# A change to a kernel

A Trainium2 kernel in Tile for eight cores. Each change is traced through the code before it is run; then its result is given, and at the end why.

## The inputs

From the reference program:

~~~python
D_MODEL = 1024
BATCH = 1
SEQ = 1024
DEPTH = 2
N_MIXERS = 2
N_SSM_LAYERS = (DEPTH + 1) // 2
N_ATT_LAYERS = DEPTH // 2
SSM_WIDTH = D_MODEL // 2
SSM_CH = 16
SSM_GROUPS = SSM_WIDTH // SSM_CH
SSM_STATE = 64
DT_MIN, DT_MAX = 1e-3, 1e-1
HEAD_DIM = 64
N_HEADS = D_MODEL // HEAD_DIM
N_KV_HEADS = N_HEADS // 4
KV_GROUP = N_HEADS // N_KV_HEADS
IDX_HEADS = max(4, D_MODEL // 128)
IDX_DIM = 64
TOPK_MAX = 256
Q_BLOCK = 128
ROPE_THETA = 10000.0
ATT_SPLITS = (N_HEADS * HEAD_DIM, N_KV_HEADS * HEAD_DIM, N_KV_HEADS * HEAD_DIM,
              IDX_HEADS * IDX_DIM, IDX_DIM, IDX_HEADS)
ATT_IN_COLS = sum(ATT_SPLITS)
D_FF = 4 * D_MODEL
NORM_EPS = 1e-6
kernel_name = "hybrid_s5_dsa_sandwich_trunk"
_drawn_inputs = setup_float32
def setup_float32(seed: int = 0) -> dict:
    key = jax.random.key(0)
    ks = jax.random.split(key, 20)
    nA, nB = N_SSM_LAYERS, N_ATT_LAYERS
    G, P, C, E = SSM_GROUPS, SSM_STATE, SSM_CH, SSM_WIDTH
    nrm = lambda k, shape, fan: jax.random.normal(k, shape, jnp.float32) * (fan ** -0.5)
    x = jax.random.normal(ks[0], (BATCH, SEQ, D_MODEL), jnp.float32)
    norm_g = 1.0 + 0.01 * jax.random.normal(ks[1], (DEPTH, 4, D_MODEL), jnp.float32)
    mlp_w1 = nrm(ks[2], (DEPTH, D_MODEL, D_FF), D_MODEL)
    mlp_w2 = nrm(ks[3], (DEPTH, D_FF, D_MODEL), D_FF)
    ssm_w_in = nrm(ks[4], (nA, D_MODEL, E), D_MODEL)
    n_idx = jnp.arange(P, dtype=jnp.float32)
    ssm_lam_re = -0.5 + 0.01 * jax.random.normal(ks[5], (nA, G, P), jnp.float32)
    ssm_lam_im = math.pi * n_idx[None, None, :] + 0.01 * jax.random.normal(ks[6], (nA, G, P), jnp.float32)
    ssm_log_dt = jax.random.uniform(ks[7], (nA, G), jnp.float32, math.log(DT_MIN), math.log(DT_MAX))
    ssm_b_re = nrm(ks[8], (nA, G, P, C), 2 * C)
    ssm_b_im = nrm(ks[9], (nA, G, P, C), 2 * C)
    ssm_c_re = nrm(ks[10], (nA, G, C, P), 2 * P)
    ssm_c_im = nrm(ks[11], (nA, G, C, P), 2 * P)
    ssm_d = jax.random.normal(ks[12], (nA, G, C), jnp.float32)
    ssm_w_glu = nrm(ks[13], (nA, E, E), E)
    ssm_w_out = nrm(ks[14], (nA, E, D_MODEL), E)
    att_w_in = nrm(ks[15], (nB, D_MODEL, ATT_IN_COLS), D_MODEL)
    att_w_out = nrm(ks[16], (nB, N_HEADS * HEAD_DIM, D_MODEL), N_HEADS * HEAD_DIM)
    return {"x": x, "norm_g": norm_g, "mlp_w1": mlp_w1, "mlp_w2": mlp_w2,
            "ssm_w_in": ssm_w_in, "ssm_lam_re": ssm_lam_re, "ssm_lam_im": ssm_lam_im,
            "ssm_log_dt": ssm_log_dt, "ssm_b_re": ssm_b_re, "ssm_b_im": ssm_b_im,
            "ssm_c_re": ssm_c_re, "ssm_c_im": ssm_c_im, "ssm_d": ssm_d,
            "ssm_w_glu": ssm_w_glu, "ssm_w_out": ssm_w_out,
            "att_w_in": att_w_in, "att_w_out": att_w_out}
def setup_float32(seed=0):
    import zlib
    import numpy as np
    out = dict(_drawn_inputs(seed))
    spreads = {}
    factors = {'ssm_lam_re': 200.0,
     'ssm_log_dt': 15.11,
     'ssm_b_re': 21.777,
     'ssm_b_im': 22.9,
     'ssm_c_re': 22.105,
     'ssm_c_im': 21.893,
     'ssm_lam_im': 6.196}
    for name, (base, spread) in spreads.items():
        noise = np.random.default_rng([zlib.crc32(name.encode()), seed]).standard_normal(out[name].shape)
        drawn = base * np.exp(spread * noise) if base else spread * noise
        out[name] = __import__('jax').numpy.asarray(drawn.astype(out[name].dtype))
    for name, factor in factors.items():
        out[name] = (out[name] * factor).astype(out[name].dtype)
    return out
def setup_inputs():
    return {k: jnp.asarray(v).astype(jnp.bfloat16) for k, v in setup_float32(0).items()}
~~~

## The kernel

This version passes the check below. Parts that the changes do not touch are left out, as marked.

~~~python
import math
from statistics import NormalDist
import numpy as np
import ml_dtypes
import concourse.bass as bass
import concourse.tile as tile
from concourse import mybir
BF = mybir.dt.bfloat16
F32 = mybir.dt.float32
AF = mybir.ActivationFunctionType
ALU = mybir.AluOpType
AX = mybir.AxisListType
S8 = ("core_a", "core_b", "hbm")
EPS = 1e-6
BIG = 1.0e30
MAGIC = 12582912.0
NPASS = 5
QMAX = (0.5, 0.2, 0.1)
def input_shard_spec():
    return {}
def _tables():
    bf = ml_dtypes.bfloat16
    j = np.arange(128)
    half = 32
    inv = 10000.0 ** (-np.arange(half, dtype=np.float64) * 2.0 / 64)
    rope = np.zeros((8, 128, 128), np.float32)
    row = np.zeros((8, 128, 8), np.float32)
    caus = np.zeros((8, 128, 1024), np.float32)
    pick = np.zeros((8, 128, 20), np.float32)
    kk = np.arange(1024)
    tkey = 8 * ((kk // 128) * 16 + kk % 16) + (kk % 128) // 16
    for r in range(8):
        t = 8 * j + r
        ang = t[:, None] * inv[None]
        pick[r, 16 * r + np.arange(16), np.arange(16)] = 1.0
        pick[r, 8 * np.arange(4) + r, 16 + np.arange(4)] = 1.0
        rope[r, :, 0:32] = np.cos(ang)
        rope[r, :, 32:64] = np.cos(ang)
        rope[r, :, 64:96] = -np.sin(ang)
        rope[r, :, 96:128] = np.sin(ang)
        n = (t + 1).astype(np.float64)
        row[r, :, 0] = 1.0 / n
        keep = n > 256.5
        z = np.array([NormalDist().inv_cdf(1.0 - 248.0 / v) if v > 256.5 else 0.0 for v in n])
        row[r, :, 1] = z
        row[r, :, 2] = 1.0 / (n * np.exp(-z * z / 2) / math.sqrt(2 * math.pi))
        row[r, :, 3] = np.where(keep, np.sqrt(256.0 / np.maximum(n - 256.0, 1)) * 1.001, 0.0)
        row[r, :, 4] = np.where(keep, 1.0, 0.0)
        row[r, :, 5] = np.where(keep, 0.0, -1.0e28)
# ... lines 50 to 52 left out
def kernel(tc, ins, outs):
# ... lines 54 to 64 left out
    V, GP, SC, PE = nc.vector, nc.gpsimd, nc.scalar, nc.tensor
    es = ExitStack()
    with es:
        cst = es.enter_context(tc.sbuf_pool(name="cst", bufs=1))
# ... lines 69 to 71 left out
        sm = es.enter_context(tc.sbuf_pool(name="sm", bufs=3))
# ... lines 73 to 77 left out
        def mm_tile(name="mmt"):
            return ps_mm.tile([128, 512], F32, name=name, tag="mm")
        def tr_tile(name="trt"):
            return ps_tr.tile([128, 1024], BF, name=name, tag="tr")
        def bigps(name="big"):
            return [ps_big.tile([128, 512], F32, name=f"{name}{i}", tag=f"big{i}") for i in range(2)]
        def s1t(name):
            return sm.tile([128, 1], F32, name=name, tag=name)
        ld = nc.sync.dma_start
        pl = nc.scalar.dma_start
        pid = nc.sync.partition_id()
        pida = nc.scalar.partition_id()
        pidg = nc.gpsimd.partition_id()
        def mine(name, pat, p):
            return ins[name][0].rearrange(pat, s=8)[bass.ds(p, 1)]
        x_sb = act.tile([128, 1024], BF, name="x_sb")
        ld(out=x_sb[:], in_=ins["x"][0].rearrange("(j r) d -> r j d", r=8)[bass.ds(pid, 1), :, :].rearrange("o j d -> (o j) d"))
        eye = cst.tile([128, 128], BF, name="eye")
        ld(out=eye[:], in_=eye_d[:, :])
        gnat = cst.tile([64, 128], BF, name="gnat")
        ld(out=gnat[:], in_=ins["norm_g"].rearrange("l i (k p) -> (l i k) p", p=128))
        pick = cst.tile([128, 20], BF, name="pick")
        pl(out=pick[:], in_=pick_d[bass.ds(pida, 1), :, :].rearrange("o j d -> (o j) d"))
        lnat = cst.tile([32, 2, 2, 64], BF, name="lnat")
        pl(out=lnat[:, 0], in_=ins["ssm_lam_re"][0].unsqueeze(1).to_broadcast([32, 2, 64]))
        pl(out=lnat[:, 1], in_=ins["ssm_lam_im"][0].unsqueeze(1).to_broadcast([32, 2, 64]))
        ldt = cst.tile([128, 4], BF, name="ldt")
        pl(out=ldt[:], in_=mine("ssm_log_dt", "(m s) -> s m", pida)[0].partition_broadcast(128))
        cnat = sp.tile([128, 4, 3, 64], BF, name="cnat")
# ... lines 107 to 112 left out
        bst = cst.tile([128, 4, 16], BF, name="bst")
        bsw = cst.tile([128, 4, 16], BF, name="bsw")
# ... lines 115 to 122 left out
        drow = cst.tile([128, 64], BF, name="drow")
        gl(out=drow[:].rearrange("p (m c) -> p m c", m=4), in_=mine("ssm_d", "(m s) c -> s m c", pidg)[0].partition_broadcast(128))
        w_blocks = {}
        def wload(key, src, shape, gate=None, pool=None):
            t = (pool or wp).tile([128, 4096], BF, name="wblk", tag="w")
            n = 1
            for s in shape[1:]:
                n *= s
            v = t[:, 0:n].rearrange("p (a b) -> p a b", a=shape[1])
            if gate is not None:
                GP.tensor_copy(t[0:1, 0:1], gate)
            ld(out=v, in_=src)
            w_blocks[key] = v
            return v
        w_in = wload("ssm_in", ins["ssm_w_in"][0].rearrange("(k p) n -> p k n", p=128), [128, 8, 512])
        qt = cst.tile([128, 161], F32, name="qt")
        ld(out=qt[:], in_=q_d[0].partition_broadcast(128))
        w_glu = sp.tile([128, 4, 512], BF, name="w_glu")
        w_so = sp.tile([128, 4, 1024], BF, name="w_so")
        ld(out=w_glu[:], in_=ins["ssm_w_glu"][0].rearrange("(m p) n -> p m n", p=128))
        grow = {}
        for gi in ((0, 1), (0, 3), (1, 1), (1, 3)):
            grow[gi] = cst.tile([128, 1024], BF, name=f"g{gi[0]}{gi[1]}")
        g4 = cst.tile([4, 1024], BF, name="g4")
        ld(out=g4[:], in_=ins["norm_g"].rearrange("l (a b) d -> b (l a) d", b=2)[1])
        ld(out=w_so[:], in_=ins["ssm_w_out"][0].rearrange("(m p) n -> p m n", p=128))
        row = cst.tile([128, 8], F32, name="row")
        rope = cst.tile([128, 128], BF, name="rope")
        caus = cst.tile([128, 1024], BF, name="caus")
        mhalf = cst.tile([128, 1], F32, name="mhalf")
        GP.memset(mhalf[:], -0.5)
        epst = cst.tile([128, 1], F32, name="epst")
        GP.memset(epst[:], EPS)
        sgn = cst.tile([128, 1], F32, name="sgn")
        GP.memset(sgn[0:64], -1.0)
        GP.memset(sgn[64:128], 1.0)
        nsgn = cst.tile([128, 1], F32, name="nsgn")
        GP.memset(nsgn[0:64], 1.0)
        GP.memset(nsgn[64:128], -1.0)
        Bpad = sp.tile([128, 4, 15, 16], BF, name="Bpad")
        GP.memset(Bpad[:], 0.0)
        XC = sp.tile([128, 4, 128], BF, name="XC")
        XS = sp.tile([128, 4, 128], BF, name="XS")
        GP.memset(XC[:, :, 0:1], 0.0)
        GP.memset(XS[:, :, 0:1], 0.0)
        u_send = sp.tile([128, 4, 128], BF, name="u_send")
        u_all = act.tile([128, 4, 128], BF, name="u_all")
        z_send = sp.tile([128, 4, 128], BF, name="z_send")
        z_all = act.tile([128, 4, 128], BF, name="z_all")
        ki_send = act.tile([64, 128], BF, name="ki_send")
        ki_all = act.tile([128, 8, 128], BF, name="ki_all")
        GP.memset(ki_all[64:128], 0.0)
        k_send = act.tile([64, 512], BF, name="k_send")
        k_all = act.tile([64, 8, 512], BF, name="k_all")
        v_send = act.tile([128, 256], BF, name="v_send")
        v_all = act.tile([128, 8, 256], BF, name="v_all")
        dp = es.enter_context(tc.tile_pool(name="dp", bufs=1, space=bass.MemoryType.DRAM))
        o_all = dp.tile([8, 128, 1024], BF, name="o_all")
        cc = es.enter_context(tc.collective(
            replica_groups=G8,
            shared_outs=[u_all[:], z_all[:], ki_all[0:64], k_all[:], v_all[:], o_all[:]], sems=6))
        s_u, s_z, s_ki, s_k, s_v, s_o = cc.sems
        def rsqrt(dst, src):
            GP.tensor_tensor(dst, src, mhalf[:], ALU.pow)
        def warm(n, rhs):
            wt = mm_tile("warm")
            for _ in range(n):
                PE.matmul(wt[:, 0:512], lhsT=eye[:], rhs=rhs, start=True, stop=True)
        gps = tr_tile("gps")
        PE.transpose(gps[:, 0:64], gnat[:], eye[0:64, 0:64])
        gT = cst.tile([128, 64], F32, name="gT")
        V.tensor_copy(gT[:], gps[:, 0:64])
        def g_evac(hT, tp, gi, hh, eng):
            if eng == "v":
                V.tensor_tensor(
                    hT[hh][:], tp[:, 0:512].rearrange("p (k t) -> p k t", k=4),
                    gT[:, 8 * gi + 4 * hh:8 * gi + 4 * hh + 4].unsqueeze(2).to_broadcast([128, 4, 128]), ALU.mult)
            else:
                for k in range(4):
                    c = 8 * gi + 4 * hh + k
                    last_evac[0] = SC.activation(hT[hh][:, k, :], tp[:, 128 * k:128 * k + 128], AF.Copy, scale=gT[:, c:c + 1])
        last_evac = [None]
        def transp(hb, gi):
            hT = [act.tile([128, 4, 128], BF, name=f"hT{i}", tag=f"hT{i}") for i in range(2)]
            for hh in range(2):
                tp = tr_tile()
                for k in range(4):
                    PE.transpose(tp[:, 128 * k:128 * k + 128], hb[hh][:, 128 * k:128 * k + 128], eye[:])
                g_evac(hT, tp, gi, hh, "a" if hh == 0 else "v")
            return hT
        def g_row(gi):
            i = 2 * gi[0] + gi[1] // 2
            for hh in range(2):
                t = mm_tile("growp")
                PE.matmul(t[:], lhsT=eye[0:4, i:i + 1].to_broadcast([4, 128]), rhs=g4[:, 512 * hh:512 * hh + 512], start=True, stop=True)
                SC.copy(grow[gi][:, 512 * hh:512 * hh + 512], t[:])
        def post_norm(ps, h_in, gi, eps_t=None, last=False):
            g = grow[gi]
            gp = [wk.tile([128, 512], F32, name=f"gp{hh}", bufs=1) for hh in range(2)]
            junk = [wk.tile([128, 512], BF, name="pjunk") for hh in range(2)]
            ss = [s1t(f"pss{hh}") for hh in range(2)]
            e = eps_t if eps_t is not None else epst
            b = s1t("pb")
            r = s1t("pr")
            SC.activation(junk[0][:], ps[0][:], AF.Square, accum_out=ss[0][:])
            V.tensor_tensor(gp[0][:], ps[0][:], g[:, 0:512], ALU.mult)
            V.scalar_tensor_tensor(b[:], ss[0][:], 1.0 / 1024, e[:], ALU.mult, ALU.add)
            SC.activation(junk[1][:], ps[1][:], AF.Square, accum_out=ss[1][:])
            bi = V.scalar_tensor_tensor(b[:], ss[1][:], 1.0 / 1024, b[:], ALU.mult, ALU.add)
            rsqrt(r[:], b[:])
            with tc.issue_after(bi.ins):
                V.tensor_tensor(gp[1][:], ps[1][:], g[:, 512:1024], ALU.mult)
            hb = []
            for hh in range(2):
                sl = slice(512 * hh, 512 * hh + 512)
                t = act.tile([128, 512], BF, name=f"hb{hh}", tag=f"hb{hh}")
                V.scalar_tensor_tensor(t[:], gp[hh][:], r[:, 0:1], h_in[:, sl], ALU.mult, ALU.add)
                hb.append(t)
            if last:
                return hb
            warm(10, junk[0][:])
            h = act.tile([128, 1024], F32, name="h", tag="h", bufs=2)
            def make_h():
                for hh in range(2):
                    sl = slice(512 * hh, 512 * hh + 512)
                    V.scalar_tensor_tensor(h[:, sl], gp[hh][:], r[:, 0:1], h_in[:, sl], ALU.mult, ALU.add)
            return hb, h, make_h
        def ms_of(hb, after=None):
            s = []
            for hh in range(2):
                junk = wk.tile([128, 512], BF, name="junk")
                t = s1t(f"mss{hh}")
                if after is not None:
                    with tc.issue_after(after.ins):
                        SC.activation(junk[:], hb[hh], AF.Square, accum_out=t[:])
                else:
                    SC.activation(junk[:], hb[hh], AF.Square, accum_out=t[:])
                s.append(t)
            m = s1t("mtot")
            V.tensor_tensor(m[:], s[0][:], s[1][:], ALU.add)
            return m
# ... lines 264 to 270 left out
        dt = cst.tile([128, 4], F32, name="dt")
        SC.activation(dt[:], ldt[:], AF.Exp)
        lri = cst.tile([128, 8], F32, name="lri")
        V.tensor_copy(lri[:], p1[:, 0:8])
        lr, li = lri[:, 0:4], lri[:, 4:8]
        lrdt = cst.tile([128, 4], F32, name="lrdt")
        th = cst.tile([128, 4], F32, name="th")
# ... lines 278 to 281 left out
        n1 = cst.tile([128, 4], F32, name="n1")
        th1 = cst.tile([128, 4], F32, name="th1")
# ... lines 284 to 287 left out
        Cst = sp.tile([128, 4, 16], F32, name="Cst")
        Csw = sp.tile([128, 4, 16], F32, name="Csw")
        def angles(q0, nq, nm):
            phi = sp.tile([128, 4, nq], F32, name="phi" + nm)
            t2 = sp.tile([128, 4, nq], F32, name="t2" + nm)
            sn = sp.tile([128, 4, nq], F32, name="sn" + nm)
            cs = sp.tile([128, 4, nq], F32, name="cs" + nm)
# ... lines 295 to 302 left out
            return t2, sn, cs
        def finish_cos(t2, cs, eng):
            eng.tensor_tensor(t2[:], t2[:], t2[:], ALU.mult)
            eng.tensor_scalar(cs[:], t2[:], -2.0, 1.0, ALU.mult, ALU.add)
        mg = sp.tile([128, 4, 17], F32, name="mg")
# ... lines 308 to 312 left out
        PR = sp.tile([128, 4, 17], F32, name="PR")
        PI = sp.tile([128, 4, 17], F32, name="PI")
# ... lines 315 to 322 left out
        xn = [sp.tile([128, 512], BF, name=f"xn{i}") for i in range(2)]
# ... lines 324 to 332 left out
        inc = cc.remote_dma_broadcast_einops(u_all[:], u_send[:], remote_sem=s_u, rearrange="R (S c) m j -> S (R c) m j")
        cc.wait_inc(s_u, inc, acquire=[u_all[:]])
        den = cst.tile([128, 4], F32, name="den")
        ta = cst.tile([128, 4], F32, name="ta")
        tc_ = cst.tile([128, 4], F32, name="tc_")
        td = cst.tile([128, 4], F32, name="td")
        nr = cst.tile([128, 4], F32, name="nr")
        fr = cst.tile([128, 4], F32, name="fr")
        fi = cst.tile([128, 4], F32, name="fi")
# ... lines 342 to 355 left out
        sfi = cst.tile([128, 4], F32, name="sfi")
        sfr = cst.tile([128, 4], F32, name="sfr")
        V.tensor_scalar(sfi[:], fi[:], sgn[:, 0:1], None, ALU.mult)
        V.tensor_scalar(sfr[:], fr[:], sgn[:, 0:1], None, ALU.mult)
        def bc(v, n):
            return v.unsqueeze(2).to_broadcast([128, 4, n])
        Bb = sp.tile([128, 4, 16], F32, name="Bb")
        Bs = sp.tile([128, 4, 16], F32, name="Bs")
        tb = sp.tile([128, 4, 16], F32, name="tb")
        tb2 = sp.tile([128, 4, 16], F32, name="tb2")
# ... lines 366 to 374 left out
        def combo(dst, P1, V1, P2, V2, a, b, op, nm):
            n = b - a
            w1 = sp.tile([128, 4, n, 16], F32, name="tw1" + nm, tag="tw1", bufs=2)
            w2 = sp.tile([128, 4, n, 16], F32, name="tw2" + nm, tag="tw2", bufs=2)
            def p_(P):
                return P[:, :, a:b].unsqueeze(3).to_broadcast([128, 4, n, 16])
            def v_(X):
                return X[:].unsqueeze(2).to_broadcast([128, 4, n, 16])
            V.tensor_tensor(w1[:], p_(P1), v_(V1), ALU.mult)
            GP.tensor_tensor(w2[:], p_(P2), v_(V2), ALU.mult)
            V.tensor_tensor(dst, w1[:], w2[:], op)
        Wst = sp.tile([128, 4, 128], BF, name="Wst")
        W2 = sp.tile([128, 4, 128], BF, name="W2")
        CA = sp.tile([128, 4, 9, 16], BF, name="CA")
        CA2 = sp.tile([128, 4, 8, 16], BF, name="CA2")
# ... lines 390 to 392 left out
        WT = sp.tile([128, 1024], BF, name="WT")
# ... lines 394 to 411 left out
        dec = sp.tile([128, 4, 128], F32, name="dec")
        GP.tensor_copy(dec[:], mg[:, :, 8:9].to_broadcast([128, 4, 128]))
        GP.memset(dec[:, :, 0:1], 0.0)
        D = sp.tile([128, 4, 128], F32, name="Dm")
        D2 = sp.tile([128, 4, 128], F32, name="Dm2")
# ... lines 417 to 419 left out
        wst = sp.tile([128, 4, 128], F32, name="wst")
# ... lines 421 to 433 left out
        eyd = sp.tile([128, 4, 8, 16], BF, name="eyd")
        GP.tensor_tensor(eyd[:], eye[:].rearrange("p (t c) -> p t c", c=16).unsqueeze(1).to_broadcast([128, 4, 8, 16]),
                         drow[:].rearrange("p (m c) -> p m c", m=4).unsqueeze(2).to_broadcast([128, 4, 8, 16]), ALU.mult)
        MT = sp.tile([128, 4, 128], BF, name="MT")
# ... lines 438 to 445 left out
        inc = cc.remote_dma_broadcast_einops(z_all[:], z_send[:], remote_sem=s_z, rearrange="R (S c) m j -> S (R c) m j")
        cc.wait_inc(s_z, inc, acquire=[z_all[:]])
        warm(9, z_send[:].rearrange("p m k -> p (m k)"))
        glps = mm_tile("glps")
# ... lines 450 to 453 left out
        sg = sp.tile([128, 512], BF, name="sg")
        SC.activation(sg[:], glps[:], AF.Sigmoid)
        zg = sp.tile([128, 512], BF, name="zg")
        V.tensor_tensor(zg[:], sg[:], z_all[:].rearrange("p m j -> p (m j)"), ALU.mult)
        mix = bigps("mix")
        for nh in range(2):
            for m in range(4):
                PE.matmul(mix[nh][:], lhsT=zg[:, 128 * m:128 * m + 128],
                          rhs=w_so[:, m, 512 * nh:512 * nh + 512], start=(m == 0), stop=(m == 3))
        h1b, h1, mk1 = post_norm(mix, x_sb, (0, 1))
        ssm_es.close()
        def gated(t, gate):
            GP.tensor_copy(t[0:1, 0:1], gate)
        def late_loads():
            for t, d_ in ((row, row_d), (rope, rope_d), (caus, caus_d)):
                gated(t, z_all[0:1, 0, 0:1])
                ld(out=t[:], in_=d_[bass.ds(pid, 1), :, :].rearrange("o j d -> (o j) d"))
        def mlp(l, hb, gi, gates, mk, wp2=None):
            w1 = ins["mlp_w1"][l].rearrange("(k p) n -> p k n", p=128)
            w2 = ins["mlp_w2"][l].rearrange("(k p) n -> p k n", p=128)
            b1 = [wload(("w1", l, i), w1[:, :, 512 * i:512 * i + 512], [128, 8, 512], gates.get(i)) for i in range(8)]
            b2 = [wload(("w2", l, i), w2[:, 4 * i:4 * i + 4, :], [128, 4, 1024], gates.get(8 + i), wp2 if i < 6 else None) for i in range(8)]
            if l == 0:
                late_loads()
            hT = transp(hb, gi)
            m = ms_of([hb[0][:], hb[1][:]], last_evac[0])
            me = s1t("me")
            V.tensor_scalar(me[:], m[:], 1.0 / 1024, EPS, ALU.mult, ALU.add)
            e2 = s1t("e2")
            V.scalar_tensor_tensor(e2[:], me[:], EPS, me[:], ALU.mult, ALU.mult)
            mes = ExitStack()
            mp = mes.enter_context(tc.sbuf_pool(name=f"mp{l}", bufs=1))
            aT = [mp.tile([128, 4, 128], BF, name=f"aT{i}") for i in range(8)]
            for i in range(8):
                ps = mm_tile("m1")
                for mm in range(4):
                    for k in range(8):
                        PE.matmul(ps[:, 128 * mm:128 * mm + 128], lhsT=b1[i][:, k, 128 * mm:128 * mm + 128],
                                  rhs=hT[k // 4][:, k % 4, :], start=(k == 0), stop=(k == 7))
                rl = wk.tile([128, 512], F32, name="rl")
                SC.activation(rl[:], ps[:], AF.Relu)
                V.tensor_tensor(aT[i][:].rearrange("p a t -> p (a t)"), rl[:], rl[:], ALU.mult)
            mk()
            ff = bigps("ff")
            order = [(k, nh) for k in range(28) for nh in range(2)] + [(k, nh) for nh in range(2) for k in range(28, 32)]
            for k, nh in order:
                PE.matmul(ff[nh][:], lhsT=aT[k // 4][:, k % 4, :],
                          rhs=b2[k // 4][:, k % 4, 512 * nh:512 * nh + 512], start=(k == 0), stop=(k == 31))
            mes.close()
            return ff, e2
        g_row((0, 3))
        g_row((1, 1))
        g_row((1, 3))
        zg_ = z_all[0:1, 0, 0:1]
        ug_ = u_all[0:1, 0, 0:1]
        g_u = {0: w_so[0:1, 0, 0:1], 1: ug_, 2: ug_}
        g_u.update({i: zg_ for i in range(3, 8)})
        w2_es = ExitStack()
        wp2 = w2_es.enter_context(tc.sbuf_pool(name="wp2", bufs=6))
        ff, e2 = mlp(0, h1b, 2, g_u, mk1, wp2)
        w2_es.close()
        h2b, h2, mk2 = post_norm(ff, h1, (0, 3), eps_t=e2)
        aw = ins["att_w_in"][0].rearrange("(k p) n -> p k n", p=128)
        w_ki = cst.tile([128, 8, 72], BF, name="w_ki")
        gated(w_ki[:, 0], zg_)
        ld(out=w_ki[:], in_=aw[:, :, 2048:2120])
        w_qi = wload("qi", aw[:, :, 1536:2048], [128, 8, 512])
        w_kv = wload("kv", aw[:, :, 1024:1536], [128, 8, 512])
        w_q = [wload(("q", i), aw[:, :, 512 * i:512 * i + 512], [128, 8, 512]) for i in range(2)]
        ao = ins["att_w_out"][0].rearrange("(k p) n -> p k n", p=128)
        w_o = [wload(("o", i), ao[:, 4 * i:4 * i + 4, :], [128, 4, 1024]) for i in range(2)]
        hT = transp(h2b, 4)
        hm = ms_of([h2b[0][:], h2b[1][:]], last_evac[0])
        r4 = s1t("r4")
        V.tensor_scalar(r4[:], hm[:], 1.0 / 1024, EPS, ALU.mult, ALU.add)
        rsqrt(r4[:], r4[:])
        att_es = ExitStack()
        ap = att_es.enter_context(tc.sbuf_pool(name="attp", bufs=1))
        ropeR = ap.tile([128, 128], F32, name="ropeR")
        V.tensor_scalar(ropeR[:], rope[:], r4[:, 0:1], None, ALU.mult)
        ropeQ = ap.tile([128, 128], F32, name="ropeQ")
        GP.tensor_scalar(ropeQ[:], ropeR[:], 0.125, None, ALU.mult)
        def rope_ap(dst, src, nh, eng, tab, nm):
            t1 = ap.tile([128, nh, 64], F32, name="rt1" + nm, tag="rt1" + nm)
            t2_ = ap.tile([128, nh, 64], F32, name="rt2" + nm, tag="rt2" + nm)
            eng.tensor_tensor(t1[:, 0:nh], src, tab[:, 0:64].unsqueeze(1).to_broadcast([128, nh, 64]), ALU.mult)
            eng.tensor_tensor(t2_[:, 0:nh, 0:32], src[:, :, 32:64], tab[:, 64:96].unsqueeze(1).to_broadcast([128, nh, 32]), ALU.mult)
            eng.tensor_tensor(t2_[:, 0:nh, 32:64], src[:, :, 0:32], tab[:, 96:128].unsqueeze(1).to_broadcast([128, nh, 32]), ALU.mult)
            eng.tensor_tensor(dst, t1[:, 0:nh], t2_[:, 0:nh], ALU.add)
        kips = mm_tile("kips")
        for k in range(8):
            PE.matmul(kips[:, 0:72], lhsT=hT[k // 4][:, k % 4, :], rhs=w_ki[:, k, :], start=(k == 0), stop=(k == 7))
        qips = mm_tile("qips")
        for k in range(8):
            PE.matmul(qips[:], lhsT=hT[k // 4][:, k % 4, :], rhs=w_qi[:, k, :], start=(k == 0), stop=(k == 7))
        kvps = mm_tile("kvps")
        for k in range(8):
            PE.matmul(kvps[:], lhsT=hT[k // 4][:, k % 4, :], rhs=w_kv[:, k, :], start=(k == 0), stop=(k == 7))
        kir = ap.tile([128, 64], BF, name="kir")
# ... lines 553 to 558 left out
        wi = cst.tile([128, 8], F32, name="wi")
        V.tensor_scalar(wi[:], kips[:, 64:72], r4[:, 0:1], 8 ** -0.5 * 64 ** -0.5, ALU.mult, ALU.mult)
        wd = ap.tile([128, 8, 128], BF, name="wd")
        for h in range(8):
            GP.tensor_scalar(wd[:, h, :], eye[:], wi[:, h:h + 1], None, ALU.mult)
        qir = ap.tile([128, 8, 64], BF, name="qir")
        rope_ap(qir[:], qips[:].rearrange("p (h d) -> p h d", d=64), 8, V, ropeR, "i")
        qitp = tr_tile("qitp")
        for n in range(8):
            PE.transpose(qitp[0:64, 128 * n:128 * n + 128], qir[:, n, :], eye[:])
        qiT = ap.tile([128, 8, 128], BF, name="qiT")
        GP.memset(qiT[64:128], 0.0)
        V.tensor_copy(qiT[0:64, 0:4].rearrange("p h t -> p (h t)"), qitp[0:64, 0:512])
        SC.copy(qiT[0:64, 4:8].rearrange("p h t -> p (h t)"), qitp[0:64, 512:1024])
        kr = ap.tile([128, 4, 64], BF, name="kr")
        rope_ap(kr[:], kvps[:, 0:256].rearrange("p (h d) -> p h d", d=64), 4, V, ropeR, "k")
        SC.activation(v_send[:], kvps[:, 256:512], AF.Copy, scale=r4[:, 0:1])
        ktp = tr_tile("ktp")
        for n in range(4):
            PE.transpose(ktp[0:64, 128 * n:128 * n + 128], kr[:, n, :], eye[:])
        SC.copy(k_send[:], ktp[0:64, 0:512])
        inc = cc.remote_dma_broadcast_einops(k_all[:], k_send[:], remote_sem=s_k, repeat="R p f -> S p R f")
        cc.wait_inc(s_k, inc, acquire=[k_all[:]])
        inc = cc.remote_dma_broadcast_einops(v_all[:], v_send[:], remote_sem=s_v, repeat="R (k a) f -> S (R a) k f", sizes={"a": 16})
        cc.wait_inc(s_v, inc, acquire=[v_all[:]])
        qT = [ap.tile([64, 8, 128], BF, name=f"qT{i}") for i in range(2)]
        for i in range(2):
            qps = mm_tile("qps")
            for k in range(8):
                PE.matmul(qps[:], lhsT=hT[k // 4][:, k % 4, :], rhs=w_q[i][:, k, :], start=(k == 0), stop=(k == 7))
            qsb = ap.tile([128, 8, 64], F32, name="qsb")
            SC.copy(qsb[:].rearrange("p h d -> p (h d)"), qps[:])
            qr = ap.tile([128, 8, 64], BF, name="qr")
            rope_ap(qr[:], qsb[:], 8, GP, ropeQ, "q")
            qtp = tr_tile("qtp")
            for n in range(8):
                PE.transpose(qtp[0:64, 128 * n:128 * n + 128], qr[:, n, :], eye[:])
            SC.copy(qT[i][:].rearrange("p h t -> p (h t)"), qtp[0:64, :])
        kis = ki_all[:].rearrange("p r (k a) -> p k r a", a=16)
        sps = bigps("sps")
        s2 = ap.tile([128, 1024], F32, name="s2")
        s01t = ap.tile([128, 1024], F32, name="s01t", tag="s01t")
        sst, sqt = [], []
        for c in range(2):
            sl = slice(512 * c, 512 * c + 512)
            for h in range(8):
                sc_ps = mm_tile("s1")
                PE.matmul(sc_ps[:], lhsT=qiT[:, h, :], rhs=kis[:, 4 * c:4 * c + 4], start=True, stop=True)
                rs = ap.tile([128, 512], BF, name="rs", bufs=3)
# ... lines 608 to 616 left out
            junk = wk.tile([128, 512], BF, name="junk")
# ... lines 618 to 628 left out
        phalf = cst.tile([128, 1], F32, name="phalf")
# ... lines 630 to 636 left out
        s2p = ap.tile([128, 1024], F32, name="s2p")
        SC.activation(s2p[:], s2[:], AF.Identity, bias=lo0[:, 0:1])
        junk2 = ap.tile([128, 1024], BF, name="junk2", tag="junk2")
        inv = None
        for p in range(NPASS):
            E_ = s1t("E")
# ... lines 643 to 669 left out
        vv = ap.tile([128, 1024], F32, name="vv", tag="s01t")
        V.scalar_tensor_tensor(vv[:], s2[:], g[:, 0:1], s2p[:], ALU.is_lt, ALU.mult)
        m16 = sm.tile([128, 16], F32, name="m16")
        V.max(m16[:, 0:8], vv[:])
        V.match_replace(out=vv[:], in_to_replace=m16[:, 0:8], in_values=vv[:], imm_value=0.0)
        sel8 = sm.tile([128, 16], F32, name="sel8")
        V.tensor_scalar(sel8[:], qt[:, 145:161], E_[:, 0:1], row[:, 4:5], ALU.is_equal, ALU.mult)
        V.max(m16[:, 8:16], vv[:])
        pk = sm.tile([128, 16], F32, name="pk")
        thr = s1t("thr")
        V.scalar_tensor_tensor(pk[:], m16[:], 1.0, sel8[:], ALU.mult, ALU.mult, accum_out=thr[:])
        V.tensor_tensor(thr[:], thr[:], row[:, 5:6], ALU.add)
        sel = ap.tile([128, 1024], BF, name="sel", tag="junk2")
        V.tensor_scalar(sel[:], s2p[:], thr[:, 0:1], None, ALU.is_ge)
        GRP = [[0], [1], [2, 7], [3, 6], [4, 5]]
        KORD = [kt for grp in GRP for kt in grp]
        ST = {kt: 16 * kt for kt in range(8)}
        W = {kt: 128 - ST[kt] for kt in range(8)}
        OFF, o_ = {}, 0
        for kt in KORD:
            OFF[kt] = o_
            o_ += W[kt]
        NP_ = o_
        kTs = [ap.tile([64, 8, 8, 16], BF, name=f"kTs{n}") for n in range(4)]
        for n in range(4):
            GP.tensor_copy(kTs[n][:], k_all[:, :, 128 * n:128 * n + 128].rearrange("p r (k a) -> p k r a", a=16))
        vext = ap.tile([128, 8, 4, 65], BF, name="vext")
        GP.memset(vext[:, :, :, 64:65], 1.0)
        GP.tensor_copy(vext[:, :, :, 0:64], v_all[:].rearrange("p k (n d) -> p k n d", d=64))
        pTs = []
        for n in range(4):
            pT = ap.tile([128, 4, NP_], BF, name=f"pT{n}")
            pTs.append(pT)
            for grp in GRP:
                stp = mm_tile("stp")
                wt = sum(W[kt] for kt in grp)
                sv = stp[:, 0:4 * wt].rearrange("p (g t) -> p g t", g=4)
                o = 0
                for kt in grp:
                    PE.matmul(sv[:, :, o:o + W[kt]], lhsT=kTs[n][:, kt].rearrange("p r a -> p (r a)"),
                              rhs=qT[n // 2][:, 4 * (n % 2):4 * (n % 2) + 4, ST[kt]:128], start=True, stop=True)
                    o += W[kt]
                o0 = OFF[grp[0]]
                SC.activation(pT[:, :, o0:o0 + wt], sv, AF.Exp)
        mT = ap.tile([128, NP_], BF, name="mT")
        mtp = [mm_tile("mtpa"), mm_tile("mtpb")]
        SPL = OFF[3]
        for kt in KORD:
# ... lines 718 to 722 left out
        oT = [ap.tile([128, 2, 128], BF, name=f"oT{n}") for n in range(4)]
        one1 = cst.tile([1, 1], BF, name="one1")
        GP.memset(one1[:], 1.0)
        for n in range(4):
# ... lines 727 to 733 left out
            ou_t = ap.tile([128, 8, 64], F32, name="ou", tag=f"rt{1 + n % 2}i")
            ou = ou_t[:].rearrange("p a b -> p (a b)").rearrange("p (g t) -> p g t", g=4)
            srow = ap.tile([1, 2, 512], BF, name="srow", bufs=1)
# ... lines 737 to 744 left out
            ri = sm.tile([128, 4], F32, name="ri")
            V.reciprocal(ri[:], tpf)
            rh = sm.tile([128, 2, 4], BF, name="rh")
# ... lines 748 to 750 left out
            for g_ in range(4):
                for x in range(2):
                    PE.matmul(rbb[0:64, 128 * g_:128 * g_ + 128], lhsT=rh[:, x, g_:g_ + 1].to_broadcast([128, 64]), rhs=eye[:],
                              start=(x == 0), stop=(x == 1))
            rv = rbb[0:64, :].rearrange("p (g t) -> p g t", g=4)
            for par in range(2):
                V.tensor_tensor(oT[n][64 * par:64 * par + 64, :, :], ou[0:64, par::2, :], rv[:, par::2, :], ALU.mult)
        mk2()
        ao_ps = bigps("ao_ps")
        order = [(k, nh) for k in range(6) for nh in range(2)] + [(k, nh) for nh in range(2) for k in range(6, 8)]
        for k, nh in order:
            PE.matmul(ao_ps[nh][:], lhsT=oT[k // 2][:, k % 2, :], rhs=w_o[k // 4][:, k % 4, 512 * nh:512 * nh + 512],
                      start=(k == 0), stop=(k == 7))
        att_es.close()
        h3b, h3, mk3 = post_norm(ao_ps, h2, (1, 1))
        g_k = {i: v_all[0:1, 0, 0:1] for i in range(8)}
        ff, e2 = mlp(1, h3b, 6, g_k, mk3)
        h4 = post_norm(ff, h3, (1, 3), eps_t=e2, last=True)
        hc = act.tile([128, 1024], BF, name="h4")
        for hh in range(2):
            GP.tensor_copy(hc[:, 512 * hh:512 * hh + 512], h4[hh][:])
        inc = cc.remote_dma_broadcast_einops(o_all[:], hc[:], remote_sem=s_o, repeat="R p f -> S R p f")
        cc.wait_inc(s_o, inc, acquire=[o_all[:]])
        nc.sync.dma_start(out=out[0].rearrange("(j r) d -> r j d", r=8), in_=o_all[:])
~~~

## The check

Each version is built for the chip and then run in the instruction-level simulator with its race detector on. The run must end, and the outputs must be finite and agree with the reference within bounds. A version can fail by a data race, a semaphore race, a deadlock, NaN or inf, wrong values, a read of memory that it has not written, or a refusal by the build. The simulator fills memory that was never written with NaN and refuses most reads of bytes that still belong to an earlier tile. Tile gives a tile its slot at its first write; tiles of one tag take their slots in the order in which the code first writes them, while other ready work may be reordered; a deadlock over slots is found when the kernel is built.

## Change 1, to the kernel above

~~~diff
--- before.py
+++ after.py
@@ -23,7 +23,7 @@
     j = np.arange(128)
     half = 32
     inv = 10000.0 ** (-np.arange(half, dtype=np.float64) * 2.0 / 64)
-    rope = np.zeros((8, 128, 128), np.float32)
+    rope = np.zeros((8, 128, 256), np.float32)
     row = np.zeros((8, 128, 8), np.float32)
     caus = np.zeros((8, 128, 1024), np.float32)
     pick = np.zeros((8, 128, 20), np.float32)
@@ -34,10 +34,8 @@
         ang = t[:, None] * inv[None]
         pick[r, 16 * r + np.arange(16), np.arange(16)] = 1.0
         pick[r, 8 * np.arange(4) + r, 16 + np.arange(4)] = 1.0
-        rope[r, :, 0:32] = np.cos(ang)
-        rope[r, :, 32:64] = np.cos(ang)
-        rope[r, :, 64:96] = -np.sin(ang)
-        rope[r, :, 96:128] = np.sin(ang)
+        c_, s_ = np.cos(ang), np.sin(ang)
+        rope[r] = np.concatenate([c_, c_, c_, c_, -s_, s_, -s_, s_], axis=1)
         n = (t + 1).astype(np.float64)
         row[r, :, 0] = 1.0 / n
         keep = n > 256.5
@@ -130,8 +128,10 @@
                 n *= s
             v = t[:, 0:n].rearrange("p (a b) -> p a b", a=shape[1])
             if gate is not None:
-                GP.tensor_copy(t[0:1, 0:1], gate)
-            ld(out=v, in_=src)
+                with tc.issue_after(gate.ins):
+                    ld(out=v, in_=src)
+            else:
+                ld(out=v, in_=src)
             w_blocks[key] = v
             return v
         w_in = wload("ssm_in", ins["ssm_w_in"][0].rearrange("(k p) n -> p k n", p=128), [128, 8, 512])
@@ -147,7 +147,7 @@
         ld(out=g4[:], in_=ins["norm_g"].rearrange("l (a b) d -> b (l a) d", b=2)[1])
         ld(out=w_so[:], in_=ins["ssm_w_out"][0].rearrange("(m p) n -> p m n", p=128))
         row = cst.tile([128, 8], F32, name="row")
-        rope = cst.tile([128, 128], BF, name="rope")
+        rope = cst.tile([128, 256], BF, name="rope")
         caus = cst.tile([128, 1024], BF, name="caus")
         mhalf = cst.tile([128, 1], F32, name="mhalf")
         GP.memset(mhalf[:], -0.5)
@@ -172,8 +172,8 @@
         ki_send = act.tile([64, 128], BF, name="ki_send")
         ki_all = act.tile([128, 8, 128], BF, name="ki_all")
         GP.memset(ki_all[64:128], 0.0)
-        k_send = act.tile([64, 512], BF, name="k_send")
-        k_all = act.tile([64, 8, 512], BF, name="k_all")
+        k_send = act.tile([128, 512], BF, name="k_send")
+        k_all = act.tile([128, 8, 512], BF, name="k_all")
         v_send = act.tile([128, 256], BF, name="v_send")
         v_all = act.tile([128, 8, 256], BF, name="v_all")
         dp = es.enter_context(tc.tile_pool(name="dp", bufs=1, space=bass.MemoryType.DRAM))
@@ -194,7 +194,7 @@
         V.tensor_copy(gT[:], gps[:, 0:64])
         def g_evac(hT, tp, gi, hh, eng):
             if eng == "v":
-                V.tensor_tensor(
+                last_dve[0] = V.tensor_tensor(
                     hT[hh][:], tp[:, 0:512].rearrange("p (k t) -> p k t", k=4),
                     gT[:, 8 * gi + 4 * hh:8 * gi + 4 * hh + 4].unsqueeze(2).to_broadcast([128, 4, 128]), ALU.mult)
             else:
@@ -202,6 +202,7 @@
                     c = 8 * gi + 4 * hh + k
                     last_evac[0] = SC.activation(hT[hh][:, k, :], tp[:, 128 * k:128 * k + 128], AF.Copy, scale=gT[:, c:c + 1])
         last_evac = [None]
+        last_dve = [None]
         def transp(hb, gi):
             hT = [act.tile([128, 4, 128], BF, name=f"hT{i}", tag=f"hT{i}") for i in range(2)]
             for hh in range(2):
@@ -462,12 +463,13 @@
                           rhs=w_so[:, m, 512 * nh:512 * nh + 512], start=(m == 0), stop=(m == 3))
         h1b, h1, mk1 = post_norm(mix, x_sb, (0, 1))
         ssm_es.close()
-        def gated(t, gate):
-            GP.tensor_copy(t[0:1, 0:1], gate)
+        scr = cst.tile([1, 4], BF, name="scr")
+        def sp_gate(src):
+            return ld(out=scr[0:1, 0:1], in_=src)
         def late_loads():
             for t, d_ in ((row, row_d), (rope, rope_d), (caus, caus_d)):
-                gated(t, z_all[0:1, 0, 0:1])
-                ld(out=t[:], in_=d_[bass.ds(pid, 1), :, :].rearrange("o j d -> (o j) d"))
+                with tc.issue_after(zg_.ins):
+                    ld(out=t[:], in_=d_[bass.ds(pid, 1), :, :].rearrange("o j d -> (o j) d"))
         def mlp(l, hb, gi, gates, mk, wp2=None):
             w1 = ins["mlp_w1"][l].rearrange("(k p) n -> p k n", p=128)
             w2 = ins["mlp_w2"][l].rearrange("(k p) n -> p k n", p=128)
@@ -493,7 +495,13 @@
                 rl = wk.tile([128, 512], F32, name="rl")
                 SC.activation(rl[:], ps[:], AF.Relu)
                 V.tensor_tensor(aT[i][:].rearrange("p a t -> p (a t)"), rl[:], rl[:], ALU.mult)
-            mk()
+            with tc.issue_after(last_dve[0].ins):
+                mk()
+            if l == 0:
+                with tc.issue_after(last_evac[0].ins):
+                    g_row((0, 3))
+                    g_row((1, 1))
+                    g_row((1, 3))
             ff = bigps("ff")
             order = [(k, nh) for k in range(28) for nh in range(2)] + [(k, nh) for nh in range(2) for k in range(28, 32)]
             for k, nh in order:
@@ -501,13 +509,11 @@
                           rhs=b2[k // 4][:, k % 4, 512 * nh:512 * nh + 512], start=(k == 0), stop=(k == 31))
             mes.close()
             return ff, e2
-        g_row((0, 3))
-        g_row((1, 1))
-        g_row((1, 3))
-        zg_ = z_all[0:1, 0, 0:1]
-        ug_ = u_all[0:1, 0, 0:1]
-        g_u = {0: w_so[0:1, 0, 0:1], 1: ug_, 2: ug_}
-        g_u.update({i: zg_ for i in range(3, 8)})
+        ug_ = sp_gate(u_all[0:1, 0, 0:1])
+        with tc.issue_after(ug_.ins):
+            zg_ = sp_gate(z_all[0:1, 0, 0:1])
+        g_u = {1: ug_, 2: ug_}
+        g_u.update({i: zg_ for i in range(3, 16)})
         w2_es = ExitStack()
         wp2 = w2_es.enter_context(tc.sbuf_pool(name="wp2", bufs=6))
         ff, e2 = mlp(0, h1b, 2, g_u, mk1, wp2)
@@ -515,13 +521,11 @@
         h2b, h2, mk2 = post_norm(ff, h1, (0, 3), eps_t=e2)
         aw = ins["att_w_in"][0].rearrange("(k p) n -> p k n", p=128)
         w_ki = cst.tile([128, 8, 72], BF, name="w_ki")
-        gated(w_ki[:, 0], zg_)
-        ld(out=w_ki[:], in_=aw[:, :, 2048:2120])
+        with tc.issue_after(zg_.ins):
+            ld(out=w_ki[:], in_=aw[:, :, 2048:2120])
         w_qi = wload("qi", aw[:, :, 1536:2048], [128, 8, 512])
         w_kv = wload("kv", aw[:, :, 1024:1536], [128, 8, 512])
         w_q = [wload(("q", i), aw[:, :, 512 * i:512 * i + 512], [128, 8, 512]) for i in range(2)]
-        ao = ins["att_w_out"][0].rearrange("(k p) n -> p k n", p=128)
-        w_o = [wload(("o", i), ao[:, 4 * i:4 * i + 4, :], [128, 4, 1024]) for i in range(2)]
         hT = transp(h2b, 4)
         hm = ms_of([h2b[0][:], h2b[1][:]], last_evac[0])
         r4 = s1t("r4")
@@ -529,16 +533,21 @@
         rsqrt(r4[:], r4[:])
         att_es = ExitStack()
         ap = att_es.enter_context(tc.sbuf_pool(name="attp", bufs=1))
-        ropeR = ap.tile([128, 128], F32, name="ropeR")
-        V.tensor_scalar(ropeR[:], rope[:], r4[:, 0:1], None, ALU.mult)
-        ropeQ = ap.tile([128, 128], F32, name="ropeQ")
-        GP.tensor_scalar(ropeQ[:], ropeR[:], 0.125, None, ALU.mult)
+        ropeR = ap.tile([128, 2, 64], F32, name="ropeR")
+        V.tensor_scalar(ropeR[:], rope[:].rearrange("p (a b) -> p a b", a=2)[:, :, 0:64], r4[:, 0:1], None, ALU.mult)
+        dg = ap.tile([128, 2, 128], BF, name="dg")
+        rhl = s1t("rhl")
+        rhb = sm.tile([128, 1], BF, name="rhb")
+        SC.copy(rhb[:], r4[:])
+        V.tensor_tensor(rhl[:], r4[:], rhb[:], ALU.subtract)
+        V.tensor_scalar(dg[:, 0, :], eye[:], r4[:, 0:1], None, ALU.mult)
+        V.tensor_scalar(dg[:, 1, :], eye[:], rhl[:, 0:1], None, ALU.mult)
         def rope_ap(dst, src, nh, eng, tab, nm):
             t1 = ap.tile([128, nh, 64], F32, name="rt1" + nm, tag="rt1" + nm)
             t2_ = ap.tile([128, nh, 64], F32, name="rt2" + nm, tag="rt2" + nm)
-            eng.tensor_tensor(t1[:, 0:nh], src, tab[:, 0:64].unsqueeze(1).to_broadcast([128, nh, 64]), ALU.mult)
-            eng.tensor_tensor(t2_[:, 0:nh, 0:32], src[:, :, 32:64], tab[:, 64:96].unsqueeze(1).to_broadcast([128, nh, 32]), ALU.mult)
-            eng.tensor_tensor(t2_[:, 0:nh, 32:64], src[:, :, 0:32], tab[:, 96:128].unsqueeze(1).to_broadcast([128, nh, 32]), ALU.mult)
+            eng.tensor_tensor(t1[:, 0:nh], src, tab[:, 0, :].unsqueeze(1).to_broadcast([128, nh, 64]), ALU.mult)
+            eng.tensor_tensor(t2_[:, 0:nh, 0:32], src[:, :, 32:64], tab[:, 1, 0:32].unsqueeze(1).to_broadcast([128, nh, 32]), ALU.mult)
+            eng.tensor_tensor(t2_[:, 0:nh, 32:64], src[:, :, 0:32], tab[:, 1, 32:64].unsqueeze(1).to_broadcast([128, nh, 32]), ALU.mult)
             eng.tensor_tensor(dst, t1[:, 0:nh], t2_[:, 0:nh], ALU.add)
         kips = mm_tile("kips")
         for k in range(8):
@@ -560,7 +569,7 @@
         V.tensor_scalar(wi[:], kips[:, 64:72], r4[:, 0:1], 8 ** -0.5 * 64 ** -0.5, ALU.mult, ALU.mult)
         wd = ap.tile([128, 8, 128], BF, name="wd")
         for h in range(8):
-            GP.tensor_scalar(wd[:, h, :], eye[:], wi[:, h:h + 1], None, ALU.mult)
+            SC.activation(wd[:, h, :], eye[:], AF.Copy, scale=wi[:, h:h + 1])
         qir = ap.tile([128, 8, 64], BF, name="qir")
         rope_ap(qir[:], qips[:].rearrange("p (h d) -> p h d", d=64), 8, V, ropeR, "i")
         qitp = tr_tile("qitp")
@@ -570,30 +579,48 @@
         GP.memset(qiT[64:128], 0.0)
         V.tensor_copy(qiT[0:64, 0:4].rearrange("p h t -> p (h t)"), qitp[0:64, 0:512])
         SC.copy(qiT[0:64, 4:8].rearrange("p h t -> p (h t)"), qitp[0:64, 512:1024])
-        kr = ap.tile([128, 4, 64], BF, name="kr")
-        rope_ap(kr[:], kvps[:, 0:256].rearrange("p (h d) -> p h d", d=64), 4, V, ropeR, "k")
+        kr = ap.tile([128, 4, 2, 64], BF, name="kr")
+        rope_ap(kr[:, :, 0, :], kvps[:, 0:256].rearrange("p (h d) -> p h d", d=64), 4, V, ropeR, "k")
+        V.tensor_copy(kr[:, :, 1, :], kr[:, :, 0, :])
         SC.activation(v_send[:], kvps[:, 256:512], AF.Copy, scale=r4[:, 0:1])
         ktp = tr_tile("ktp")
         for n in range(4):
-            PE.transpose(ktp[0:64, 128 * n:128 * n + 128], kr[:, n, :], eye[:])
-        SC.copy(k_send[:], ktp[0:64, 0:512])
+            PE.transpose(ktp[:, 128 * n:128 * n + 128], kr[:, n].rearrange("p a d -> p (a d)"), eye[:])
+        SC.copy(k_send[:], ktp[:, 0:512])
         inc = cc.remote_dma_broadcast_einops(k_all[:], k_send[:], remote_sem=s_k, repeat="R p f -> S p R f")
         cc.wait_inc(s_k, inc, acquire=[k_all[:]])
         inc = cc.remote_dma_broadcast_einops(v_all[:], v_send[:], remote_sem=s_v, repeat="R (k a) f -> S (R a) k f", sizes={"a": 16})
         cc.wait_inc(s_v, inc, acquire=[v_all[:]])
-        qT = [ap.tile([64, 8, 128], BF, name=f"qT{i}") for i in range(2)]
+        swp = cst.tile([128, 2, 2, 32], BF, name="swp")
+        e4 = eye[:].rearrange("p (b h d) -> p b h d", b=2, h=2)
+        GP.tensor_copy(swp[:, :, 0], e4[:, :, 1])
+        GP.tensor_copy(swp[:, :, 1], e4[:, :, 0])
+        rtp = mm_tile("rtp")
+        for x in range(2):
+            for y in range(2):
+                PE.matmul(rtp[:, 128 * x:128 * x + 128], lhsT=rope[:, 128 * x:128 * x + 128], rhs=dg[:, y, :], start=(y == 0), stop=(y == 1))
+        rT = ap.tile([128, 2, 128], BF, name="rT")
+        SC.copy(rT[:].rearrange("p a t -> p (a t)"), rtp[:, 0:256])
+        qT = []
         for i in range(2):
-            qps = mm_tile("qps")
-            for k in range(8):
-                PE.matmul(qps[:], lhsT=hT[k // 4][:, k % 4, :], rhs=w_q[i][:, k, :], start=(k == 0), stop=(k == 7))
-            qsb = ap.tile([128, 8, 64], F32, name="qsb")
-            SC.copy(qsb[:].rearrange("p h d -> p (h d)"), qps[:])
-            qr = ap.tile([128, 8, 64], BF, name="qr")
-            rope_ap(qr[:], qsb[:], 8, GP, ropeQ, "q")
-            qtp = tr_tile("qtp")
-            for n in range(8):
-                PE.transpose(qtp[0:64, 128 * n:128 * n + 128], qr[:, n, :], eye[:])
-            SC.copy(qT[i][:].rearrange("p h t -> p (h t)"), qtp[0:64, :])
+            qp = mm_tile("qp")
+            for c in range(4):
+                for k in range(8):
+                    PE.matmul(qp[:, 128 * c:128 * c + 128], lhsT=w_q[i][:, k, 128 * c:128 * c + 128], rhs=hT[k // 4][:, k % 4, :],
+                              start=(k == 0), stop=(k == 7))
+            qs = ap.tile([128, 4, 128], BF, name="qs", bufs=2)
+            SC.activation(qs[:].rearrange("p c t -> p (c t)"), qp[:], AF.Copy, scale=0.125)
+            rp = mm_tile("rp")
+            PE.matmul(rp[:], lhsT=swp[:].rearrange("p a b d -> p (a b d)"), rhs=qs[:].rearrange("p c t -> p (c t)"), start=True, stop=True)
+            qt_ = ap.tile([128, 4, 128], BF, name=f"qT{i}")
+            qt2 = ap.tile([128, 4, 128], BF, name="qt2", bufs=2)
+            V.tensor_tensor(qt2[:], rp[:].rearrange("p (c t) -> p c t", c=4), rT[:, 1, :].unsqueeze(1).to_broadcast([128, 4, 128]), ALU.mult)
+            V.tensor_tensor(qt_[:], qs[:], rT[:, 0, :].unsqueeze(1).to_broadcast([128, 4, 128]), ALU.mult)
+            V.tensor_tensor(qt_[:], qt_[:], qt2[:], ALU.add)
+            qT.append(qt_)
+        vg_ = sp_gate(v_all[0:1, 0, 0:1])
+        ao = ins["att_w_out"][0].rearrange("(k p) n -> p k n", p=128)
+        w_o = [wload(("o", i), ao[:, 4 * i:4 * i + 4, :], [128, 4, 1024], vg_) for i in range(2)]
         kis = ki_all[:].rearrange("p r (k a) -> p k r a", a=16)
         sps = bigps("sps")
         s2 = ap.tile([128, 1024], F32, name="s2")
@@ -677,6 +704,7 @@
         V.max(m16[:, 8:16], vv[:])
         pk = sm.tile([128, 16], F32, name="pk")
         thr = s1t("thr")
+        bi_ = last_dve[0]
         V.scalar_tensor_tensor(pk[:], m16[:], 1.0, sel8[:], ALU.mult, ALU.mult, accum_out=thr[:])
         V.tensor_tensor(thr[:], thr[:], row[:, 5:6], ALU.add)
         sel = ap.tile([128, 1024], BF, name="sel", tag="junk2")
@@ -690,9 +718,9 @@
             OFF[kt] = o_
             o_ += W[kt]
         NP_ = o_
-        kTs = [ap.tile([64, 8, 8, 16], BF, name=f"kTs{n}") for n in range(4)]
+        kTs = [ap.tile([128, 8, 8, 16], BF, name=f"kTs{n}") for n in range(4)]
         for n in range(4):
-            GP.tensor_copy(kTs[n][:], k_all[:, :, 128 * n:128 * n + 128].rearrange("p r (k a) -> p k r a", a=16))
+            V.tensor_copy(kTs[n][:], k_all[:, :, 128 * n:128 * n + 128].rearrange("p r (k a) -> p k r a", a=16))
         vext = ap.tile([128, 8, 4, 65], BF, name="vext")
         GP.memset(vext[:, :, :, 64:65], 1.0)
         GP.tensor_copy(vext[:, :, :, 0:64], v_all[:].rearrange("p k (n d) -> p k n d", d=64))
@@ -706,8 +734,10 @@
                 sv = stp[:, 0:4 * wt].rearrange("p (g t) -> p g t", g=4)
                 o = 0
                 for kt in grp:
-                    PE.matmul(sv[:, :, o:o + W[kt]], lhsT=kTs[n][:, kt].rearrange("p r a -> p (r a)"),
-                              rhs=qT[n // 2][:, 4 * (n % 2):4 * (n % 2) + 4, ST[kt]:128], start=True, stop=True)
+                    for x in range(2):
+                        hs = slice(64 * x, 64 * x + 64)
+                        PE.matmul(sv[:, x::2, o:o + W[kt]], lhsT=kTs[n][hs, kt].rearrange("p r a -> p (r a)"),
+                                  rhs=qT[n // 2][hs, 2 * (n % 2):2 * (n % 2) + 2, ST[kt]:128], start=True, stop=True)
                     o += W[kt]
                 o0 = OFF[grp[0]]
                 SC.activation(pT[:, :, o0:o0 + wt], sv, AF.Exp)
@@ -755,7 +785,8 @@
             rv = rbb[0:64, :].rearrange("p (g t) -> p g t", g=4)
             for par in range(2):
                 V.tensor_tensor(oT[n][64 * par:64 * par + 64, :, :], ou[0:64, par::2, :], rv[:, par::2, :], ALU.mult)
-        mk2()
+        with tc.issue_after(bi_.ins):
+            mk2()
         ao_ps = bigps("ao_ps")
         order = [(k, nh) for k in range(6) for nh in range(2)] + [(k, nh) for nh in range(2) for k in range(6, 8)]
         for k, nh in order:
@@ -763,7 +794,7 @@
                       start=(k == 0), stop=(k == 7))
         att_es.close()
         h3b, h3, mk3 = post_norm(ao_ps, h2, (1, 1))
-        g_k = {i: v_all[0:1, 0, 0:1] for i in range(8)}
+        g_k = {i: vg_ for i in range(16)}
         ff, e2 = mlp(1, h3b, 6, g_k, mk3)
         h4 = post_norm(ff, h3, (1, 3), eps_t=e2, last=True)
         hc = act.tile([128, 1024], BF, name="h4")
~~~

### Trace

1. Hunks, in order.
   - `_tables`: rope is widened to 256 columns.
   - `wload`: the Pool gate copy becomes `tc.issue_after(gate.ins)`.
   - rope tile: [128, 256]. `k_send` and `k_all` grow from 64 to 128 partitions.
   - `g_evac`: records `last_dve`.
   - `gated` is replaced by `scr` and `sp_gate`; `late_loads` is ordered behind `zg_`.
   - `mlp`: `mk()` is ordered behind `last_dve`, and the `g_row` calls move inside for l == 0.
   - Gate tables cover keys up to 15. The `w_o` loads move to after `vg_`.
   - `ropeR` becomes [128, 2, 64]; `dg`, `rhl`, `rhb` are new; `rope_ap` indexes `tab[:, 0/1]`.
   - `wd` is built on ScalarE.
   - `kr` is duplicated, so `ktp` fills 128 partitions.
   - The q path computes transposed q directly, with `swp`, `rtp`, `rT`, `qp`, `rp`.
   - `kTs` has 128 partitions and is copied on VectorE.
   - The score matmul splits into x = 0, 1 on partition halves, both into `stp` (tag "mm").
   - `mk2` is ordered behind `bi_`; `g_k` holds `vg_`.

2. Rope table. `concatenate([c_, c_, c_, c_, -s_, s_, -s_, s_])` is 8 × 32 = 256 columns. The view `a=2` sliced `[:, :, 0:64]` gives a=0: cos, cos and a=1: -sin, sin. `tab[:, 1, 0:32]` multiplies `src[:, :, 32:64]` and is -sin; `tab[:, 1, 32:64]` is sin. These equal the old columns 64:96 and 96:128. The `row_d`/`rope_d` declarations are partly left out, so whether they take their shape from the array is not visible.

3. Gates. Is each gate name bound before use? `late_loads` reads `zg_` when called inside `mlp(0, ...)`, and `zg_ = sp_gate(...)` is executed before that call. `g_u` has no key 0, and `gates.get(0)` returns None, which takes the `else` branch. `sp_gate` returns the result of `ld`, whose `.ins` is used on the same sync engine. Three DMAs write `scr[0:1, 0:1]`; Tile tracks write after write on it, and nothing reads it.

4. Could a sync-queue gate starve something that the gate itself needs? The z gate waits for the z broadcast. That needs the `ssm_in` block, `qt` and the early constants, whose loads are traced earlier. `w_glu` and `w_so` are also traced earlier. The v gate needs `w_ki`, `w_kv`, `rope` and h2, whose weights are all loaded ahead of it. `w_o` follows `vg_` and is first read by `ao_ps`. Tag "w" is first written in the order qi, kv, q0, q1, o0, o1, then the blocks of layer 1, as before. No cycle appears.

5. Dropping `GP.tensor_copy(t[0:1, 0:1], gate)` makes the load the tile's first write. It covers all of view `v`: 8 × 512 or 4 × 1024 elements, the full 4096. The slot's old readers are then waited on by the DMA itself. Nothing remains unwritten.

6. `last_dve` and `g_row`. In `mlp`, `transp` runs before `mk()`, so `last_dve[0]` is an instruction. `bi_` is taken after `transp(h2b, 4)`, so it is bound too, and it is older than `mk2`. The `g_row` calls at l == 0 still come before `post_norm(ff, h1, (0, 3))`, the first reader of any of those three rows. `growp` takes mm slots after the eight `m1` tiles, whose readers do not depend on `growp`.

7. r4 split. `dg[:, 0, :]` is eye × r4 rounded to BF, and `dg[:, 1, :]` is eye × (r4 − bf16(r4)). `rtp` with start at y=0 and stop at y=1 gives (rope column)ᵀ scaled by r4 per token. For x=0, then x=1, the start at x=1 clears the bank's bits after columns 0:128 have finished accumulating; data stay, as the Trainium skill states in "PSUM — Partial Sum Buffer". `rT` therefore holds scaled cos and signed sin, [128, 2, 128].

8. q path. `qp[:, 128c:128c+128]` is w_q columns 128c.. by tokens, so partition 64x+d of chunk c is head 8i+2c+x. K = 128, and four groups follow one another in one bank, each complete before the next starts. `swp[:, :, 0] = e4[:, :, 1]` makes row (b, 0, d) of `rp` equal to qs row (b, 1, d), and the reverse for half 1. Then `qt2 = rp * [-s, s]` and `qt_ = qs * cos + qt2`: the rotation is right. `qt2`'s multiply has one PSUM input. The 0.125 is in `qs` and r4 is in `rT`, so the old scale is kept. `qs` and `qt2` have two buffers for two trips.

9. k path. `kr[:, n]` is [128, 2, 64], and the flattened transpose gives 128 rows with head n in rows 0–63 and again in 64–127. `V.tensor_copy` writes the second copy before the transposes, by tracked dependency. `k_send` [128, 512] fills `k_all` [128, 8, 512] on all partitions through the same `repeat`. Every byte that `kTs` reads is written.

10. Score indices. For n=0, x=0: `qT[0][0:64, 0:2]` holds heads 0 and 2, written to `sv[:, 0::2]`. For x=1: `qT[0][64:128, 0:2]` holds heads 1 and 3, to `sv[:, 1::2]`. For n=3: chunks 2:4 of `qT[1]` are heads 12 to 15. The arithmetic is right. For `grp = [0]`, W = 128, and each matmul writes 2 × 128 columns of one 512-column bank.

11. Are those two matmuls ordered well enough? x=0 has `lhsT=kTs[n][0:64, kt]`, so K = 64 on array rows 0–63. x=1 has `kTs[n][64:128, kt]`, rows 64–127. The row position follows the operand's start partition. Both outputs are 128 partitions of the same `stp` tile, which is one 2 KiB bank, hence the same bank and all four quadrants. They are issued back to back with nothing between.

12. Does TensorE's queue order close it? The Trainium skill's "TensorE: Matmul & The Clock Gate" says that matmuls start and complete in program order, but also that tiles in distinct row groups run concurrently, starting about 4 ns apart. Each streams 256 columns here, far longer than 4 ns. "PSUM — Partial Sum Buffer" says that different row tiles may not access one bank at the same time, that software must order them, and that two such writes into one bank × quadrant raise a collision at four or more columns. Disjoint columns do not help, since the conflict goes by bank × quadrant. Tile gives two TensorE instructions queue order only, so no semaphore separates them.

13. Does the pattern repeat? For `[2, 7]`, kt=2 writes 2 × 96 columns for x=0, then x=1, and kt=7 writes 2 × 16 for each; row tiles alternate 0, 64, 0, 64 into the one bank. That makes 8 × 2 matmuls for each of four n. The earlier form used partitions 0–63 only, a single row tile.

14. Remaining places. `wd` on ScalarE is SBUF to SBUF with a per-partition scale, which is legal. `kTs` copies on VectorE are SBUF to SBUF. The attention pool loses `ropeQ`, `qsb`, `qr` and the "rt1q"/"rt2q" tiles, more than `qs`, `qt2`, `rT` and `dg` add. `ou` still uses tags `rt1i` and `rt2i`, made by `rope_ap(..., "i")`.

15. Weighing. Addresses, values, gates and slots hold in the lines shown. The one fault is in the score matmuls: two row tiles write one PSUM bank in all quadrants with no wait between them, on every schedule that keeps them adjacent. The forecast is a PSUM bank conflict reported as a race at the first `stp`; the remaining doubt is whether the checker models concurrency of row tiles.

Verdict before the run: it fails with a data race (chance of passing: 24 in 100).

### Result

The version failed with a data race.

~~~text
concourse.bass_interp.WorkerRaceCondition: Worker process crashed during simulation: 6 (exit code 1), 8 (exit code 1)
Worker 6 raised bass_rust.PsumBankConflict: PSUM bank conflict (core 5): PE WRITE(stp_1495) and the earlier PE WRITE(stp_1495) both use PSUM bank 1, partitions 0-31, and nothing orders them: the earlier instruction is PE instruction #1296 and engine PE is only synchronized with PE instructions through #1288. PSUM collision: two Tensor Engine matmuls from different row tiles (stationary operands at SBUF partitions 0 and 64, tiling mode 64x128) write the same PSUM bank quadrant (partitions 0-127 and 0-127) without ordering. The PE array runs different row tiles of one tiling mode concurrently; o [cut]
Prior Instruction I-1496 :  PE Matmult out=[dt.float32@stp_1495_set:[[512, 128], [256, 2], [1, 128]]] in=[dt.bfloat16@qT0_1236_set:[[512, 64], [1, 256]], dt.bfloat16@kTs0_1483_set:[[1024, 64], [1, 128]]] start_tensor_calc=True stop_tensor_calc=True tile_size=(64, 128) tile_position=(0, 0) ldweights=False  layer=timed_kernel
Current Instruction I-1497 :  PE Matmult out=[dt.float32@stp_1495_set+128:[[512, 128], [256, 2], [1, 128]]] in=[dt.bfloat16@qT0_1236_set+32768:[[512, 64], [1, 256]], dt.bfloat16@kTs0_1483_set+65536:[[1024, 64], [1, 128]]] start_tensor_calc=True stop_tensor_calc=True tile_size=(64, 128) tile_position=(64, 0) ldweights=False  update:S[PE_88]+=2 layer=timed_kernel
Prior Instruction Traceback:
File "kernel.py", line 739, in kernel
PE.matmul(sv[:, x::2, o:o + W[kt]], lhsT=kTs[n][hs, kt].rearrange("p r a -> p (r a)"),
Current Instruction Traceback:
File "kernel.py", line 739, in tile_own_
~~~

## Trying a fix

Steps 11 to 13 found this. I-1496 and I-1497 are its x=0 and x=1 matmuls for `grp = [0]`, at tile positions (64x, 0), both in `stp_1495`, bank 1; core 5's PE is synchronized only through #1288, before #1296. The message is cut after "; o".

~~~diff
--- before.py
+++ after.py
@@ -730,16 +730,16 @@
             pTs.append(pT)
             for grp in GRP:
-                stp = mm_tile("stp")
                 wt = sum(W[kt] for kt in grp)
-                sv = stp[:, 0:4 * wt].rearrange("p (g t) -> p g t", g=4)
-                o = 0
-                for kt in grp:
-                    for x in range(2):
-                        hs = slice(64 * x, 64 * x + 64)
-                        PE.matmul(sv[:, x::2, o:o + W[kt]], lhsT=kTs[n][hs, kt].rearrange("p r a -> p (r a)"),
+                o0 = OFF[grp[0]]
+                for x in range(2):
+                    hs = slice(64 * x, 64 * x + 64)
+                    stp = mm_tile("stp")
+                    sv = stp[:, 0:2 * wt].rearrange("p (g t) -> p g t", g=2)
+                    o = 0
+                    for kt in grp:
+                        PE.matmul(sv[:, :, o:o + W[kt]], lhsT=kTs[n][hs, kt].rearrange("p r a -> p (r a)"),
                                   rhs=qT[n // 2][hs, 2 * (n % 2):2 * (n % 2) + 2, ST[kt]:128], start=True, stop=True)
-                    o += W[kt]
-                o0 = OFF[grp[0]]
-                SC.activation(pT[:, :, o0:o0 + wt], sv, AF.Exp)
+                        o += W[kt]
+                    SC.activation(pT[:, x::2, o0:o0 + wt], sv, AF.Exp)
         mT = ap.tile([128, NP_], BF, name="mT")
         mtp = [mm_tile("mtpa"), mm_tile("mtpb")]
~~~

Each `stp` now takes writes from one row tile only, and a reused slot waits for the Exp that read it, which waited for its matmuls. At most 2 × 128 columns are used, and `x::2` keeps the head order. The mm tiles in this loop double from 20 to 40, each freed by its own Exp, so no slot cycle appears. What remains is a later fault that the first one hid, or the extra BF rounding of q. Chance of passing: 84 in 100.

The patched version passed the check.

The passing run bears out steps 11 to 13 and shows no second fault behind the first; it was not run on a chip. The patch cures the fault: the two row tiles write different `stp` tiles, and a slot's reuse waits for its Exp. `kr`, `k_send` and `qt_` keep the change's form. It gives up the single Exp for each group, 40 in place of 20, and holds two mm slots where one served. The printed code shows no other place to mend.

## Why change 1 failed

The deciding rule is in the Trainium skill's "PSUM — Partial Sum Buffer": different row tiles of one tiling mode may not write one bank quadrant at once, and software must order them. Before the change, keys and queries lay on partitions 0–63 only, so all score matmuls were of one row tile, for which queue order is enough.

A run on a chip would be expected to suffer from it: the same page gives error 1004 for such pairs at four or more columns, and the first pair writes 256 columns each. This kernel was not run on a chip.

The trace in hindsight. The forecast was right: a PSUM bank conflict reported as a race at the first `stp`. Steps 11 and 12 decided it, and step 13's count holds: over the whole `GRP`, eight kt times two is 16 matmuls for each n. The patched version keeps the layouts of steps 8 and 9 and the head indices of step 10, with `x::2` moved from `sv` to the Exp's output, and its outputs agree with the reference, which supports those steps.

The result settles step 15's doubt: the checker does model the concurrency of row tiles. Step 2 left the shapes of `row_d` and `rope_d` open because their declarations are left out; the patched version passed with them. Step 14's pool comparison was not summed, but the allocation succeeded. The trace named no second fault, and none appeared.

To carry over. When a change makes matmuls start their operands at different partitions, and so use different row tiles, check that no two of them in one tiling mode write the same PSUM bank quadrant without a wait or an explicit drain between them; disjoint columns and Tile's queue order do not protect them.
